# Transformer layer: attention with sinks, output projection, gated feed-forward, final norm

A Trainium2 kernel in raw Bass, and a series of changes to it. Each change is traced through the code, then its result is given.

The kernel runs one layer over 512 rows of 2048 columns in float32 and builds each product with the weights from three products of high and low halves. The sync queue streams weights through four `raw` slots; the Scalar engine writes the high halves `w_hi`, the Vector engine the low halves `w_lo`, and the Tensor engine consumes both. The mixed rows `x_mix[n]` are squared, transposed and spilled to `x_mid`. Gate and up weights pass through the three-slot ring `t_raw` in 176 doubles, four to each of 44 tiles, and each tile goes through `gu_out` to `gu_mid` in DRAM, to be read back in five chunks of eight and one of four for the down projection. Hand-written semaphore counts order the engines, the DMAs and the memory that buffers share.

## The inputs

The reference program's inputs, by name, type and shape:

~~~text
x: float32 [1, 512, 2048]
attn_norm: float32 [1, 2048]
w_in: float32 [1, 2048, 4352]
sinks: float32 [1, 16]
out_norm_a: float32 [1, 1024]
out_norm_b: float32 [1, 1024]
w_out: float32 [1, 2048, 2048]
ffn_norm: float32 [1, 2048]
w_gate: float32 [1, 2048, 5632]
w_up: float32 [1, 2048, 5632]
w_down: float32 [1, 5632, 2048]
final_norm: float32 [2048]
~~~

## The kernel

This version passes the check below. Parts that the changes do not touch are left out, as marked.

~~~python
import numpy as np
import concourse.bass as bass
from concourse import mybir
from concourse.alu_op_type import AluOpType as ALU
ACT = mybir.ActivationFunctionType
AX_X = mybir.AxisListType.X
F32 = mybir.dt.float32
F32R = mybir.dt.float32r
BYTES = 4
P = 128
SEQ = 512
D = 2048
DH = 64
HEADS = 16
D_A = HEADS * DH
D_KV = 2 * DH
IN_COLS = 3 * D_A + D_A + 2 * D_KV
FF = 5632
EPS = 1e-6
NT = SEQ // P
KD = D // P
NC = D // SEQ
PAIRS = HEADS // 2
RING = 4
AHEAD = RING - 1
UNIT = 512
WINDOW = 128
BIG = 1.0e30
FLOOR = 3.0e38
U_KVB = 0
U_PAIR = 8
U_OUT = U_PAIR + 16 * PAIRS
U_DOWN = U_OUT + 64
TILES = FF // P
CHUNK = 8
CHUNKS = (TILES - 4) // CHUNK
U_LAST = U_DOWN + 4 * CHUNK * CHUNKS
G_MIX = 8
G_DOWN = G_MIX + NC
TAKEN_MIX = 4 * G_DOWN
TAKEN_DOWN = TAKEN_MIX + 16 * CHUNKS
DOUBLES = KD // 4
QUAD = 7
HALF = SEQ // 2
RING_T = 3
ALL_T = DOUBLES * TILES
LOOP_G = 6
BANK_Q, BANK_K, BANK_V = 0, 1, 4
BANK_S = (2, 3)
BANK_PT, BANK_O = 5, 7
BANK_G = (0, 4, 6, 1)
BANK_X = (2, 3, 5, 7)
BANK_SET = (BANK_G, BANK_X)
START_SPLITS = ([(0, 0), (0, 1)], [(0, 2)], [(0, 3), (1, 0)], [(1, 1)])
FIRST_SQ = 4 * (NC - 1)
LAST = [(t, n) for n in range(NC) for t in (0, 1)] + [(t, n) for t in (2, 3) for n in range(NC)]
LAST_BANK = (0, 4, 6, 1, 2, 3, 5, 7)
PRODUCTS = [(1, 6, 0, 0), (4, 0, 0, 1), (0, 4, 1, 0), (6, 3, 1, 1), (2, 5, 2, 0), (3, 1, 2, 1), (5, 2, 3, 0)]
BOTH, CROSS, OTHER, SPREAD = 0, 1, 2, 3
S_A = [(3, 2, 0, 0, 512, 768), (2, 3, 0, 0, 384, 384), (0, 3, 384, 0, 128, 0), (1, 2, 0, 0, 256, 128)]
S_B = [(0, 2, 0, 0, 128, 0), (1, 2, 128, 0, 256, 128), (2, 3, 0, 128, 256, 384), (3, 3, 256, 256, 256, 640)]
E_A = {b: (e, k0) for b, _, _, k0, _, e in S_A}
E_B = {b: (e, k0) for b, _, _, k0, _, e in S_B}
PT_A = [[(0, (0, 1, 2, 3), 0)], [(1, (1, 2, 3), 0), (3, (3,), 384)], [(2, (2, 3), 0)]]
PT_B = [[(0, (0, 1), 0), (1, (1, 2), 256)], [(2, (2, 3), 0), (3, (3,), 256)]]
ROUNDS = 10
HEAD = [("A", 0, 0), ("A", 1, 3), ("B", 0, 6), ("B", 1, 8)]
def build(nc, x, attn_norm, w_in, sinks, out_norm_a, out_norm_b, w_out, ffn_norm,
# ... lines 69 to 132 left out
    T_SIZE, RAW_SIZE, S_SIZE = 14336, 9216, 7168
# ... lines 134 to 168 left out
    bank = [nc.alloc_psum_tensor(f"bank{i}", [P, 512], F32) for i in range(8)]
    def sem(name):
        return nc.alloc_semaphore(name)
# ... lines 172 to 176 left out
    xt_ready, xt_hi_done, xt_lo_done = sem("xt_ready"), sem("xt_hi_done"), sem("xt_lo_done")
    sq_done, sq_last_done, total_done, mean_done, inv_done = sem("sq_done"), sem("sq_last_done"), sem("total_done"), sem("mean_done"), sem("inv_done")
    wide_done, rbc_ready, rbc_done = sem("wide_done"), sem("rbc_ready"), sem("rbc_done")
    acc_taken, gains_turned, gains_done = sem("acc_taken"), sem("gains_turned"), sem("gains_done")
# ... lines 181 to 194 left out
    gs_done, silu_done, act_done = sem("gs_done"), sem("silu_done"), sem("act_done")
    x_spilled, x_back = sem("x_spilled"), sem("x_back")
    s_raw_done, s_sum_done, s_hi_done, s_lo_done = sem("s_raw_done"), sem("s_sum_done"), sem("s_hi_done"), sem("s_lo_done")
    t_loaded = [sem(f"t_loaded{r}") for r in range(RING_T)]
    t_sum_done, t_hi_done, t_lo_done, t_used = sem("t_sum_done"), sem("t_hi_done"), sem("t_lo_done"), sem("t_used")
    crossed_done, post_done = sem("crossed_done"), sem("post_done")
    gu_stored = [sem(f"gu_stored{r}") for r in range(2)]
    gu_loaded = [sem(f"gu_loaded{k}") for k in range(CHUNK)]
    neg_gain_done, sign_done = sem("neg_gain_done"), sem("sign_done")
    neg_done, gfin_loaded = sem("neg_done"), sem("gfin_loaded")
# ... lines 205 to 210 left out
    G_ATTN, G_FFN, G_OUT = 0, KD, 2 * KD
    block = nc.Block()
    block.__enter__()
    def col_in(kind, p):
        return {"q": 0, "k": D_A, "v": 2 * D_A, "qb": 3 * D_A}[kind] + p * P
    def ahead(v4, s):
        return (v4, AHEAD) if s == 0 else (v4 + 1, s - 1)
    def x_bank(k):
        return bank[BANK_X[k % 4]]
    def mix_bank(n, q):
        return bank[BANK_SET[n % 2][q]]
    def last_weights(n, k):
        if n == 0:
            return w_hi[:, k, :], w_lo[:, k, :]
        return last_hi[:, 4 * n + k - 4, :], last_lo[:, 4 * n + k - 4, :]
    def mix_act(k):
        return (act_hi[:, k, :], act_lo[:, k, :]) if k < 4 else (act2_hi[:, k - 4, :], act2_lo[:, k - 4, :])
    def with_bank(blocks, i):
        return max(j for j, b in enumerate(blocks) if b[1] == blocks[i][1]) + 1
    def wait_group(eng, group, t, last_unit):
        if t < NT - 1:
            eng.wait_ge(grp_ready, 3 * group + t + 1)
        else:
            eng.wait_ge(w_used, last_unit + 1)
    def half_banks(gj, which):
        return bank[BANK_SET[gj % 2][which]][:, :].rearrange("p (a c) -> p a c", c=HALF)
    def double_loads(r, g, d):
        for dst, w in ((t_raw[r][:, 0:2, :, :], w_gate2), (t_raw[r][:, 7:9, :, :], w_up2)):
            yield (dst.rearrange("p j q c -> p (j q) c"),
                   w[512 * d:512 * (d + 1), bass.ds(g * P, P)].rearrange("(k p) c -> p k c", p=P))
    @block.sync
    def _(sp):
        def load(u4, s, src, first=False):
            if not first:
                sp.wait_ge(w_lo_done, 4 * u4 - 3 + s)
            dst = raw[:, s, :]
            if len(src.shape) == 3:
                dst = dst.rearrange("p (k c) -> p k c", c=P)
            sp.dma_start(dst, src).then_inc(raw_loaded[s], 16)
        def tall(w, j, col):
            return w[512 * j:512 * (j + 1), bass.ds(col, P)].rearrange("(k p) c -> p k c", p=P)
        sp.dma_start(ident[:, :], c_ident).then_inc(ident_loaded, 16)
        for n in range(2 * NC):
            cols = slice(256 * n, 256 * (n + 1))
            sp.dma_start(x_first[:, :, cols], x2[:, cols].rearrange("(t p) c -> p t c", p=P)).then_inc(x_loaded[n], 16)
            if n % 2:
                load(0, n // 2, tall(w_in2, n // 2, 4 * D_A), first=True)
        for j in range(4):
            load(1, j, tall(w_in2, j, 4 * D_A + D_KV))
        with sp.Fori(0, PAIRS) as p:
            for c, kind in enumerate(("q", "k", "v", "qb")):
                for j in range(4):
                    load(U_PAIR // 4 + 4 * p + c, j, tall(w_in2, j, col_in(kind, p)))
        with sp.Fori(0, 2) as g:
            for n in range(NC):
                for k in range(4):
                    load(U_OUT // 4 + 4 * g + n, k, w_out2[bass.ds(g * 512 + P * k, P), 512 * n:512 * (n + 1)])
        for n in range(NC):
            for k in range(8):
                load((U_OUT + 32 + 8 * n + k) // 4, k % 4, w_out2[D_A + P * k:D_A + P * (k + 1), 512 * n:512 * (n + 1)])
        def load_double(i, j):
            r = j % RING_T
            g, d = LOOP_G * i + j // DOUBLES, j % DOUBLES
            loads = list(double_loads(r, g, d))
            sp.wait_ge(t_lo_done, 24 * i + j - 2)
            for dst, src in loads:
                sp.dma_start(dst, src).then_inc(t_loaded[r], 16)
        def store_gu(i, gj):
            dst = gu_mid[bass.ds(LOOP_G * i + gj, 1), :, :].rearrange("o p c -> p (o c)")
            sp.wait_ge(post_done, 4 * (LOOP_G * i + gj) + 4)
            sp.dma_start(dst, gu_out[gj % 2][:, :, :].rearrange("p a c -> p (a c)")).then_inc(gu_stored[gj % 2], 16)
        sp.wait_ge(w_lo_done, U_DOWN)
        for dst, src in double_loads(2, 0, 2):
            sp.dma_start(dst, src).then_inc(t_loaded[2], 16)
        for j in range(3, 8):
            load_double(0, j)
        with sp.Fori(0, 7) as i:
            for j in range(8, 32):
                load_double(i, j)
                if j % 4 == 2:
                    store_gu(i, j // 4 - 2)
        def load_gu(i, k):
            src = gu_mid[bass.ds(8 * i + k, 1), :, :].rearrange("o p c -> p (o c)")
            if isinstance(i, int) and i < 2:
                sp.wait_ge(gu_stored[k % 2], 16 * (4 * i + k // 2 + 1))
            if not (isinstance(i, int) and i == 0):
                sp.wait_ge(act_lo_done, 16 + 8 * (i - 1) + k + 1)
            sp.dma_start(gu_s[k][:, :, :].rearrange("p a c -> p (a c)"), src).then_inc(gu_loaded[k], 16)
        def load_down(i, s):
            n, k = s // 8, s % 8
            load(U_DOWN // 4 + 8 * i + s // 4, s % 4, w_down2[bass.ds(i * 1024 + P * k, P), 512 * n:512 * (n + 1)])
        load_gu(0, 0)
        sp.wait_ge(t_lo_done, ALL_T - 2)
        for s in range(4):
            load_down(0, s)
        for k in (1, 2):
            sp.wait_ge(t_lo_done, ALL_T - 1)
            load_gu(0, k)
        for k in (3, 4):
            sp.wait_ge(t_lo_done, ALL_T)
            load_gu(0, k)
        store_gu(7, 0)
        sp.wait_ge(t_used, ALL_T)
        for k in (5, 6, 7):
            load_gu(0, k)
        sp.wait_ge(x_spilled, 16 * NC)
        for t in range(NT):
            sp.dma_start(x_res[:, t, :], x_mid[P * t:P * (t + 1), :]).then_inc(x_back, 16)
        for s in range(4, 32):
            load_down(0, s)
            if s == 15:
                store_gu(7, 1)
            if 16 <= s < 24:
                load_gu(1, s - 16)
        for r in range(2):
            sp.wait_ge(gu_stored[r], 16 * TILES // 2)
        with sp.Fori(1, CHUNKS - 1) as i:
            for s in range(32):
                load_down(i, s)
                if 8 <= s < 16:
                    load_gu(i + 1, s - 8)
        for s in range(32):
            load_down(CHUNKS - 1, s)
            if 8 <= s < 12:
                load_gu(CHUNKS, s - 8)
        for n in range(NC):
            for k in range(4):
                load(U_LAST // 4 + n, k, w_down2[FF - 512 + P * k:FF - 512 + P * (k + 1), 512 * n:512 * (n + 1)])
        for t in range(NT - 1):
            sp.wait_ge(scaled, t + 1)
            sp.dma_start(out2[P * t:P * (t + 1), :], x_res[:, t, :]).then_inc(stored, 16)
        sp.wait_ge(scaled, NT)
        sp.dma_start(out2[P * (NT - 1):SEQ, 0:D // 2], x_res[:, NT - 1, 0:D // 2]).then_inc(stored, 16)
        sp.wait_ge(stored, 16 * (NT + 1))
    @block.tensor
    def _(pe):
        def three(out_ap, st_hi, st_lo, mv_hi, mv_lo, start, stop):
            nc.tensor.matmul(out_ap, st_hi, mv_hi, start=start, stop=False, skip_group_check=True)
            nc.tensor.matmul(out_ap, st_hi, mv_lo, start=False, stop=False, skip_group_check=True)
            return nc.tensor.matmul(out_ap, st_lo, mv_hi, start=False, stop=stop, skip_group_check=True)
        def turn_x(k):
            if k >= 4:
                pe.wait_ge(xt_lo_done, k - 3)
            b = x_bank(k)
            for t in range(NT):
                mm = nc.tensor.transpose(b[:, P * t:P * (t + 1)], x_first[:, t, P * k:P * (k + 1)], ident[:, :])
            mm.then_inc(xt_ready, 1)
        def turn_mix(n):
            pe.wait_ge(grp_taken, 4 * (G_MIX + n) + 4)
            for q in range(NT):
                b = mix_bank(n, q)
                for t in range(NT):
                    mm = nc.tensor.transpose(b[:, P * t:P * (t + 1)], x_mix[n][:, t, P * q:P * (q + 1)], ident[:, :])
                mm.then_inc(xt_ready, 1)
        def spread_r(wide, count, b):
            pe.wait_ge(wide_done, count)
            for t in range(NT):
                mm = nc.tensor.matmul(bank[b][:, P * t:P * (t + 1)], wide[:, t, :], ident[:, :], start=True, stop=True)
            mm.then_inc(rbc_ready, 1)
        def tall_unit(u4, j, b, hh, hl):
            pe.wait_ge(w_lo_done, 4 * u4 + j + 1)
            for k in range(4):
                ws = slice(P * k, P * (k + 1))
                mm = three(bank[b][:, :], w_hi[:, j, ws], w_lo[:, j, ws], hh[:, 4 * j + k, :], hl[:, 4 * j + k, :],
                           j == 0 and k == 0, j == 3 and k == 3)
            mm.then_inc(w_used, 1)
        def wide_products(t, b, ah, al, k, slot, first, last):
            ts = slice(P * t, P * (t + 1))
            nc.tensor.matmul(b[:, :], ah[:, ts], w_hi[:, slot, :], start=first, stop=False, skip_group_check=True)
            nc.tensor.matmul(b[:, :], ah[:, ts], w_lo[:, slot, :], start=False, stop=False, skip_group_check=True)
            return nc.tensor.matmul(b[:, :], al[:, ts], w_hi[:, slot, :], start=False, stop=last, skip_group_check=True)
# ... lines 382 to 409 left out
        def double(i, j):
            r, gj, d = j % RING_T, j // DOUBLES, j % DOUBLES
            pe.wait_ge(t_lo_done, 24 * i + j + 1)
            for q in range(2):
                sh, sl = s_hi[2 * d + q], s_lo[2 * d + q]
                for ti, si, which, h in PRODUCTS:
                    b = bank[BANK_SET[gj % 2][which]][:, HALF * h:HALF * (h + 1)]
                    mm = three(b, t_hi[r][:, ti, q, :], t_lo[r][:, ti, q, :], sh[:, si, :], sl[:, si, :],
                               d == 0 and q == 0 and h == 0, d == DOUBLES - 1 and q == 1)
            mm.then_inc(t_used, 1)
        def down_unit(i, s):
# ... lines 421 to 425 left out
            for t in range(NT):
                if k == 0 and isinstance(i, int) and i == 0 and n < 2:
                    pe.wait_ge(post_done, 4 * (TILES - 1 + n))
                elif k == 0:
                    pe.wait_ge(grp_taken, 4 * group + t - 7)
# ... lines 431 to 471 left out
        def turn_v():
            for t in range(NT):
                mm = nc.tensor.transpose(bank[BANK_O][:, P * t:P * (t + 1)], proj[0][:, P * t:P * (t + 1)], ident[:, :])
            return mm
# ... lines 476 to 561 left out
        for k in range(8):
# ... lines 563 to 565 left out
            if k == 1:
                pe.wait_ge(gains_loaded, 16)
                nc.tensor.transpose(bank[BANK_Q][:, 0:KD], gain_rows[0:KD, 0:P],
                                    ident[0:KD, 0:KD]).then_inc(gains_turned, 1)
        pe.wait_ge(gains_done, 1)
        for s in range(8):
# ... lines 572 to 579 left out
            if s == 6:
                pe.wait_ge(xt_lo_done, KD)
                spread_r(squares[:, :].rearrange("p (t c) -> p t c", c=P), 1, BANK_PT)
        pe.wait_ge(rbc_done, 1)
# ... lines 584 to 619 left out
        with pe.Fori(0, 7) as i:
            for j in range(8, 32):
                if j % 4 == 0:
                    pe.wait_ge(post_done, 4 * (LOOP_G * i + j // 4 - 1))
                double(i, j)
        for s in range(32):
# ... lines 626 to 649 left out
    def _(act):
        def split(u4, s, wait_slot=True):
            act.wait_ge(raw_loaded[s], 16 * (u4 + 1))
            if wait_slot:
                act.wait_ge(w_used, 4 * u4 + s - 3)
            nc.scalar.activation(w_hi[:, s, :], raw[:, s, :], ACT.Copy).then_inc(w_hi_done, 1)
        def x_high(k):
            act.wait_ge(xt_ready, k + 1)
            nc.scalar.activation(h_hi[:, k, :], x_bank(k)[:, :], ACT.Copy,
                                 scale=gains[:, G_ATTN + k:G_ATTN + k + 1]).then_inc(xt_hi_done, 1)
        def x_square(src, n, out_ap, before):
            for t in range(NT):
                if before + 4 * n + t > 0:
                    act.wait_ge(sq_done, before + 4 * n + t)
                nc.scalar.activation(out_ap, src[:, t, :], ACT.Square,
                                     accum_out=sums[:, t, n:n + 1]).then_inc(sq_done, 1)
        def q_high(kind, src, count, done):
            act.wait_ge(acc_taken, count)
            for h in range(2):
                own = slice(DH * h, DH * (h + 1))
                nc.scalar.activation(q_both[kind][h][own, :], src[own, :], ACT.Copy).then_inc(done, 1)
        def k_high(count, swap):
            act.wait_ge(acc_taken, count)
            for h in range(2):
                own, to = slice(DH * h, DH * (h + 1)), 1 - h if swap else h
                nc.scalar.activation(k_both["A"][h][DH * to:DH * (to + 1), :], proj[1][own, :],
                                     ACT.Copy).then_inc(ka_hi_done, 1)
        def exps(a, h, blocks, i0):
# ... lines 678 to 688 left out
            if kind == "B":
                nc.scalar.activation(sink_exp[:, 4 * h - 8:4 * h - 4], low[:, 4 * h:4 * h + 4], ACT.Exp,
                                     bias=sink[:, bass.ds(2 * a + h - 2, 1)], scale=1.0).then_inc(sink_done, 1)
        def pt_high(a, h, r):
            kind, _, r0 = HEAD[h]
            n = P * sum(len(q) for _, q, _ in (PT_A if kind == "A" else PT_B)[r])
            act.wait_ge(pt_ready, ROUNDS * a + r0 + r + 1)
            if not (isinstance(a, int) and a == 0 and r0 + r < 2):
                act.wait_ge(pv_done, ROUNDS * a + r0 + r - 1)
            nc.scalar.activation(pt_hi[:, (r0 + r) % 2, 0:n], bank[BANK_PT][:, 0:n], ACT.Copy).then_inc(pt_hi_done, 1)
# ... lines 699 to 705 left out
        def o_square(a, j):
            act.wait_ge(o_taken, 4 * a + 2 * j + 2)
            if not (isinstance(a, int) and a == 0 and j == 0):
                act.wait_ge(sq_added, 2 * a + j)
            nc.scalar.activation(squares[:, :], o_t[:, bass.ds(PAIRS * j + a, 1), :].rearrange("p o c -> p (o c)"),
                                 ACT.Square).then_inc(o_sq_done, 1)
# ... lines 712 to 767 left out
        def pair(p, a):
            for s in range(16):
# ... lines 770 to 780 left out
                if s == 2 and a is None:
                    kv_high(0)
        act.dma_start(gain_rows[0:KD, 0:P], attn_norm[0, :].rearrange("(k p) -> k p", p=P)).then_inc(gains_loaded, 16)
        act.wait_ge(gains_done, 1)
        for n in range(NC):
# ... lines 786 to 793 left out
        for dst, src in ((dist, c_dist), (lnm, c_lnm), (band, c_band), (slope, c_slope), (sink, sinks[0, :].partition_broadcast(P))):
            act.dma_start(dst[:, :], src).then_inc(consts_loaded, 16)
        for src, r0, n in ((ffn_norm, 0, KD), (out_norm_a, KD, PAIRS), (out_norm_b, KD + PAIRS, PAIRS)):
            act.dma_start(gain_rows[r0:r0 + n, P:2 * P], src[0, :].rearrange("(k p) -> k p", p=P)).then_inc(gains_loaded, 16)
        for s in range(3, 8):
            split(*ahead(s // 4, s % 4))
# ... lines 800 to 803 left out
        pair(1, 0)
        with act.Fori(2, 5) as p:
            pair(p, p - 1)
        kv_high(1)
        with act.Fori(5, PAIRS) as p:
            pair(p, p - 1)
        def act_high(g, k):
            act.wait_ge(o_taken, (14, 30, 16, 32)[g])
            if g == 3:
                act.wait_ge(ssq_ready, 1)
            dst = act_hi if g < 3 else act2_hi
            nc.scalar.activation(dst[:, k, :], o_t[:, 4 * g + k, :], ACT.Copy,
                                 scale=gains[:, G_OUT + 4 * g + k:G_OUT + 4 * g + k + 1]).then_inc(act_hi_done, 1)
        def s_high(j):
            act.wait_ge(s_sum_done, 3 * (j + 1))
            nc.scalar.activation(s_hi[j][:, :, :].rearrange("p a c -> p (a c)"),
                                 s_raw[:, 2:9, :].rearrange("p a c -> p (a c)"), ACT.Copy).then_inc(s_hi_done, 1)
        def s_gained(j):
            n, q = j // 2, j % 2
            k = 4 * n + q
            act.wait_ge(xt_ready, KD + k + 3)
            if j > 0:
                act.wait_ge(s_lo_done, j)
# ... lines 827 to 831 left out
        def mix_taken(n):
            act.wait_ge(grp_taken, 4 * (G_MIX + n) + 4)
            x_square(x_mix[n], n, junk[:, :], FIRST_SQ)
            act.dma_start(x_mid[:, 512 * n:512 * (n + 1)].rearrange("(t p) c -> p t c", p=P), x_mix[n][:, :, :]).then_inc(x_spilled, 16)
        def t_high(i, j):
            r = j % RING_T
            act.wait_ge(t_sum_done, 2 * (24 * i + j) + 2)
            if not (isinstance(i, int) and i == 0 and j < RING_T):
                act.wait_ge(t_used, 24 * i + j - 2)
            nc.scalar.activation(t_hi[r][:, :, :, :].rearrange("p a q c -> p (a q c)"),
                                 t_raw[r][:, 1:8, :, :].rearrange("p a q c -> p (a q c)"), ACT.Copy).then_inc(t_hi_done, 1)
        def cross(i, gj):
            b = half_banks(gj, CROSS)
            act.wait_ge(t_used, 4 * (LOOP_G * i + gj) + 4)
            if not (isinstance(i, int) and i == 0 and gj == 0):
                act.wait_ge(post_done, 4 * (LOOP_G * i + gj) - 2)
            nc.scalar.activation(crossed[:, 0:2, :], b, ACT.Copy).then_inc(crossed_done, 1)
            nc.scalar.activation(crossed[:, 2, :], b[:, 0, :], ACT.Copy).then_inc(crossed_done, 1)
# ... lines 850 to 859 left out
                        for n in range(NC):
                            act.dma_start(x_mix[n][:, :, :],
                                          x2[:, 512 * n:512 * (n + 1)].rearrange("(t p) c -> p t c", p=P)).then_inc(x_again[n], 16)
                    attend(s, PAIRS - 1)
                    if s == 1:
                        q_high("B", proj[1], 4 * PAIRS + 2, qb_hi_done)
                if g == 1 and s == 0:
                    o_lower(PAIRS - 1, 3)
                    o_square(PAIRS - 1, 1)
                if g == 1 and s == 0:
                    act_high(1, 3)
                if s >= 13:
                    act_high(g + 1, s - 13)
        for n in range(NC):
            for k in range(8):
                if 8 * n + k + AHEAD < 32:
                    split(U_OUT // 4 + 8 + 2 * n + (k + AHEAD) // 4, (k + AHEAD) % 4)
                if n == 0 and k == 0:
                    act_high(2, 3)
                if n == 0 and k < 4:
                    act_high(3, k)
                if n == 0:
                    continue
                if k == 1:
                    mix_taken(n - 1)
                if k == 3:
                    s_gained(2 * n - 2)
                if k == 4:
                    s_high(2 * n - 2)
                if k == 5:
                    s_gained(2 * n - 1)
                if k == 6:
                    s_high(2 * n - 1)
                if n == 3 and k == 3:
                    act.wait_ge(x_spilled, 48)
                    act.wait_ge(y_done, 16)
                    act.wait_ge(sq_done, FIRST_SQ + 12)
                    act.wait_ge(xt_ready, KD + 12)
                    for r in range(2):
                        for dst, src in double_loads(r, 0, r):
                            act.dma_start(dst, src).then_inc(t_loaded[r], 16)
        t_high(0, 0)
        t_high(0, 1)
        mix_taken(NC - 1)
        act.wait_ge(w_used, U_DOWN)
        t_high(0, 2)
        s_gained(6)
        s_high(6)
        s_gained(7)
        s_high(7)
        for j in range(3, 8):
            t_high(0, j)
            if j == 6:
                cross(0, 0)
        with act.Fori(0, 7) as i:
            for j in range(8, 32):
                t_high(i, j)
                if j % 4 == 2:
                    cross(i, j // 4 - 1)
        def silu(i, k):
            act.wait_ge(gs_done, 8 * i + k + 1)
            nc.scalar.activation(gu_s[k][:, 0, :], gu_s[k][:, 0, :], ACT.Silu).then_inc(silu_done, 1)
        def down_high(i, k):
            act.wait_ge(act_done, 8 * i + k + 1)
            if isinstance(i, int) and i == 0:
                act.wait_ge(t_used, ALL_T - 2)
            else:
                act.wait_ge(w_used, U_DOWN + 32 * (i - 1) + 24 + k + 1)
            nc.scalar.activation(down_hi[:, k, :], gu_s[k][:, 0, :], ACT.Copy).then_inc(act_hi_done, 1)
        def ahead_down(i, s):
            split(U_DOWN // 4 + 8 * i + (s + AHEAD) // 4, (s + AHEAD) % 4)
        def down(i, next_tiles):
            first = isinstance(i, int) and i == 0
            for s in range(32):
                ahead_down(i, s)
# ... lines 935 to 958 left out
        down(0, CHUNK)
        with act.Fori(1, CHUNKS - 1) as i:
            down(i, CHUNK)
        down(CHUNKS - 1, 4)
        def squares_of(m0, count):
            for m in range(m0, m0 + count):
                t, n = LAST[m]
                act.wait_ge(grp_taken, TAKEN_DOWN + m + 1)
                act.wait_ge(sq_done, FIRST_SQ + 16 + m)
                nc.scalar.activation(junk[:, :], x_res[:, t, 512 * n:512 * (n + 1)], ACT.Square,
                                     accum_out=sums[:, t, n:n + 1]).then_inc(sq_done, 1)
        split(U_LAST // 4, AHEAD)
        done = 0
# ... lines 972 to 985 left out
    def _(dve):
        def split(u4, s):
            dve.wait_ge(w_hi_done, 4 * u4 + s + 1)
            nc.vector.tensor_tensor(w_lo[:, s, :], raw[:, s, :], w_hi[:, s, :].bitcast(F32), ALU.subtract).then_inc(w_lo_done, 1)
        def x_low(k):
            dve.wait_ge(xt_hi_done, k + 1)
            nc.vector.scalar_tensor_tensor(h_lo[:, k, :], x_bank(k)[:, :], gains[:, G_ATTN + k:G_ATTN + k + 1],
                                           h_hi[:, k, :].bitcast(F32), ALU.mult, ALU.subtract).then_inc(xt_lo_done, 1)
        def low_half(dst, src, hi, q, count, done):
            dve.wait_ge(q, count)
            nc.vector.tensor_tensor(dst, src, hi.bitcast(F32), ALU.subtract).then_inc(done, 1)
        def q_low(kind, src, q, count, done):
            dve.wait_ge(q, count)
            for h in range(2):
                own, other = slice(DH * h, DH * (h + 1)), slice(DH * (1 - h), DH * (2 - h))
                b = q_both[kind][h]
                nc.vector.tensor_tensor(b[other, :], src[own, :], b[own, :].bitcast(F32), ALU.subtract).then_inc(done, 1)
        def row_means(count):
            dve.wait_ge(sq_done, FIRST_SQ + 16 * (count - 1))
            nc.vector.tensor_reduce(total[:, :], sums[:, :, :], AX_X, ALU.add).then_inc(total_done, 1)
            dve.wait_ge(total_done, count)
            nc.vector.tensor_scalar(mean[:, 0:NT], total[:, :], 1.0 / D, EPS, ALU.mult, ALU.add).then_inc(mean_done, 1)
        def widen_r(wide, scale):
            for t in range(NT):
                ins = nc.vector.tensor_scalar(wide[:, t, :], ones[:, :], scale[:, t:t + 1], None, ALU.mult)
            ins.then_inc(wide_done, 1)
        def take(dst, b, factor, used):
            dve.wait_ge(w_used, used)
            nc.vector.scalar_tensor_tensor(dst, bank[b][:, :], factor, r_bc[:, :], ALU.mult, ALU.mult).then_inc(acc_taken, 1)
        def set_bias(a, h):
            kind, odd, _ = HEAD[h]
# ... lines 1017 to 1021 left out
        def lows(a, h, blocks, i0):
# ... lines 1023 to 1032 left out
            if kind == "B":
                dve.wait_ge(low_done, 16 * a + 4 * h + 4)
                four = low[:, 4 * h:4 * h + 4]
                nc.vector.tensor_scalar(four, four, neg_sink[:, bass.ds(2 * a + h - 2, 1)], None, ALU.min).then_inc(sunk, 1)
        def denominators(a, h):
            four = slice(4 * h, 4 * h + 4)
# ... lines 1039 to 1044 left out
        def pt_low(a, h, r):
            kind, _, r0 = HEAD[h]
            n = P * sum(len(q) for _, q, _ in (PT_A if kind == "A" else PT_B)[r])
            buf = (r0 + r) % 2
            low_half(pt_lo[:, buf, 0:n], bank[BANK_PT][:, 0:n], pt_hi[:, buf, 0:n], pt_hi_done, ROUNDS * a + r0 + r + 1, pt_lo_done)
        def take_o(a, h):
            odd = HEAD[h][1]
            own = slice(DH * odd, DH * (odd + 1))
            dve.wait_ge(o_low_done, 4 * a + h + 1)
            nc.vector.tensor_tensor(o_t[own, bass.ds(PAIRS * (h // 2) + a, 1), :].rearrange("p o c -> p (o c)"),
                                    bank[BANK_O][own, :], o_low[own, :], ALU.add).then_inc(o_taken, 1)
# ... lines 1056 to 1107 left out
        def pair(p, a):
            u = U_PAIR + 16 * p
            for s in range(16):
# ... lines 1111 to 1140 left out
                if s == 15 and a is None:
                    dve.wait_ge(gains_turned, 2)
                    nc.vector.tensor_copy(gains[:, KD:2 * KD + 2 * PAIRS], bank[BANK_PT][:, 0:KD + 2 * PAIRS]).then_inc(gains_done, 1)
                    dve.wait_ge(gains_done, 2)
                    nc.vector.tensor_scalar(neg_gain[:, :], gains[:, G_FFN:G_FFN + KD], -1.0, None, ALU.mult).then_inc(neg_gain_done, 1)
        for kind in "AB":
            for h in range(2):
                rest = slice(DH * (1 - h), DH * (2 - h))
                nc.vector.memset(k_lo[kind][h][rest, :].bitcast(F32), 0.0).then_inc(k_rest_zero, 1)
        dve.wait_ge(gains_turned, 1)
        nc.vector.tensor_copy(gains[:, 0:KD], bank[BANK_Q][:, 0:KD]).then_inc(gains_done, 1)
        dve.wait_ge(gains_done, 1)
        for n in range(NC):
# ... lines 1154 to 1184 left out
        def act_low(g, k):
            dst, hi = (act_lo, act_hi) if g < 3 else (act2_lo, act2_hi)
            dve.wait_ge(act_hi_done, 4 * g + k + 1)
            nc.vector.scalar_tensor_tensor(dst[:, k, :], o_t[:, 4 * g + k, :],
                                           gains[:, G_OUT + 4 * g + k:G_OUT + 4 * g + k + 1],
                                           hi[:, k, :].bitcast(F32), ALU.mult, ALU.subtract).then_inc(act_lo_done, 1)
# ... lines 1191 to 1198 left out
        def add_mix(n):
            for t in range(NT):
                wait_group(dve, G_MIX + n, t, U_OUT + 32 + 8 * n + 7)
                xt = x_mix[n][:, t, :]
                nc.vector.scalar_tensor_tensor(xt, mix_bank(n, t)[:, :], inv[:, 4 + t:5 + t], xt, ALU.mult, ALU.add).then_inc(grp_taken, 1)
# ... lines 1204 to 1211 left out
        def s_sums(j):
            dve.wait_ge(s_raw_done, 5 * (j + 1))
            nc.vector.tensor_tensor(s_raw[:, 3:5, :], s_raw[:, 1:9:7, :], s_raw[:, 0:1, :].broadcast_to([P, 2, HALF]), ALU.add).then_inc(s_sum_done, 1)
            nc.vector.tensor_tensor(s_raw[:, 5:7, :], s_raw[:, 7:9, :], s_raw[:, 0:2, :], ALU.subtract).then_inc(s_sum_done, 1)
            dve.wait_ge(s_sum_done, 3 * j + 2)
            nc.vector.scalar_tensor_tensor(s_raw[:, 7, :], s_raw[:, 8, :], -1.0, s_raw[:, 7, :], ALU.mult, ALU.subtract).then_inc(s_sum_done, 1)
        def s_low(j):
            dve.wait_ge(s_hi_done, j + 1)
            nc.vector.tensor_tensor(s_lo[j][:, :, :], s_raw[:, 2:9, :], s_hi[j][:, :, :].bitcast(F32), ALU.subtract).then_inc(s_lo_done, 1)
        def t_sums(i, j):
            r = j % RING_T
            x = t_raw[r][:, :, :, :].rearrange("p a q c -> p a (q c)")
            dve.wait_ge(t_loaded[r], 32 * (8 * i + j // RING_T + 1))
            nc.vector.tensor_tensor(x[:, 2:6, :].rearrange("p (a b) c -> p a b c", b=2),
                                    x[:, 0:9:8, :].unsqueeze(2).broadcast_to([P, 2, 2, HALF]),
                                    x[:, 1:8:6, :].unsqueeze(1).broadcast_to([P, 2, 2, HALF]), ALU.add).then_inc(t_sum_done, 1)
            nc.vector.tensor_tensor(x[:, 6, :], x[:, 7, :], x[:, 1, :], ALU.subtract).then_inc(t_sum_done, 1)
        def t_low(i, j):
            r = j % RING_T
            dve.wait_ge(t_hi_done, 24 * i + j + 1)
            nc.vector.tensor_tensor(t_lo[r][:, :, :, :].rearrange("p a q c -> p (a q c)"),
                                    t_raw[r][:, 1:8, :, :].rearrange("p a q c -> p (a q c)"),
                                    t_hi[r][:, :, :, :].rearrange("p a q c -> p (a q c)").bitcast(F32), ALU.subtract).then_inc(t_lo_done, 1)
        def post_first(i, gj):
            g, z, b = LOOP_G * i + gj, gu_out[gj % 2], half_banks(gj, BOTH)
            dve.wait_ge(t_used, 4 * g + 4)
            dve.wait_ge(crossed_done, 2 * g + 2)
            if not (isinstance(i, int) and i == 0 and gj < 2):
                dve.wait_ge(gu_stored[gj % 2], 16 * (3 * i + gj // 2))
            nc.vector.tensor_tensor(z[:, 0:4:3, :], b, crossed[:, 0:2, :], ALU.subtract).then_inc(post_done, 1)
            nc.vector.tensor_tensor(z[:, 1:3, :], b, crossed[:, 1:3, :], ALU.add).then_inc(post_done, 1)
        def post_second(i, gj):
            g, z = LOOP_G * i + gj, gu_out[gj % 2]
            dve.wait_ge(post_done, 4 * g + 2)
            nc.vector.tensor_tensor(z[:, 1:3, :], half_banks(gj, OTHER), z[:, 1:3, :], ALU.add).then_inc(post_done, 1)
            dve.wait_ge(post_done, 4 * g + 3)
            nc.vector.tensor_tensor(z[:, 1:3, :], half_banks(gj, SPREAD)[:, 0:1, :].broadcast_to([P, 2, HALF]), z[:, 1:3, :],
                                    ALU.add).then_inc(post_done, 1)
        for k in range(4):
# ... lines 1251 to 1281 left out
                if n == 0 and k < 4:
                    act_low(3, k)
                if n == 0 and k == 4:
                    add_a(NC - 1)
                    dve.wait_ge(y_done, 16)
                if n == 0:
                    continue
                if k == 0:
                    add_mix(n - 1)
                if k == 3:
                    s_sums(2 * n - 2)
                if k == 4:
                    s_low(2 * n - 2)
                if k == 5:
                    s_sums(2 * n - 1)
                if k == 6:
                    s_low(2 * n - 1)
        t_sums(0, 0)
        t_sums(0, 1)
        t_low(0, 0)
        t_low(0, 1)
        add_mix(NC - 1)
        t_sums(0, 2)
        s_sums(6)
        t_low(0, 2)
        s_low(6)
        s_sums(7)
        t_sums(0, 3)
        s_low(7)
        row_means(2)
        t_low(0, 3)
        t_sums(0, 4)
        dve.wait_ge(inv_done, 3)
        nc.vector.tensor_copy(r2_sign[:, 0:2], inv[:, 0:2]).then_inc(sign_done, 1)
        nc.vector.tensor_scalar(r2_sign[:, 2:4], inv[:, 2:4], -1.0, None, ALU.mult).then_inc(sign_done, 1)
        dve.wait_ge(sign_done, 2)
        dve.wait_ge(x_spilled, 16 * NC)
        widen_r(r2_wide, r2_sign)
        t_sums(0, 5)
        t_low(0, 4)
        dve.wait_ge(rbc_ready, 2)
        nc.vector.tensor_copy(r2_bc[:, :], bank[BANK_X[3]][:, :]).then_inc(rbc_done, 1)
        t_sums(0, 6)
        t_low(0, 5)
        t_sums(0, 7)
        t_low(0, 6)
        post_first(0, 0)
        with dve.Fori(0, 7) as i:
            for j in range(8, 32):
                t_sums(i, j)
                t_low(i, j - 1)
                if j % 4 == 0:
                    post_second(i, j // 4 - 2)
                if j % 4 == 3:
                    post_first(i, j // 4 - 1)
        t_low(7, 7)
        post_second(7, 0)
        def gate_scaled(i, k):
            dve.wait_ge(gu_loaded[k], 16 * (i + 1))
            nc.vector.tensor_tensor(gu_s[k][:, 0, :], gu_s[k][:, 0, :], r2_bc[:, :], ALU.mult).then_inc(gs_done, 1)
        def gate_times_up(i, k):
            dve.wait_ge(silu_done, 8 * i + k + 1)
            nc.vector.tensor_tensor(gu_s[k][:, 0, :], gu_s[k][:, 0, :], gu_s[k][:, 1, :], ALU.mult).then_inc(act_done, 1)
        def down_low(i, k):
            low_half(down_lo[:, k, :], gu_s[k][:, 0, :], down_hi[:, k, :], act_hi_done, 16 + 8 * i + k + 1, act_lo_done)
        def ahead_down(i, s):
            split(U_DOWN // 4 + 8 * i + (s + AHEAD) // 4, (s + AHEAD) % 4)
        def add_down(i, n, t):
            cols = slice(512 * n, 512 * (n + 1))
            wait_group(dve, G_DOWN + 4 * i + n, t, U_DOWN + 32 * i + 8 * n + 7)
            nc.vector.scalar_tensor_tensor(x_res[:, t, cols], mix_bank(n, t)[:, :], r2_sign[:, t:t + 1], x_res[:, t, cols],
                                           ALU.mult, ALU.add).then_inc(grp_taken, 1)
        def down(i, next_tiles):
            first = isinstance(i, int) and i == 0
            for s in range(32):
                ahead_down(i, s)
                if s == 0 and not first:
                    down_low(i, CHUNK - 1)
                if first and s + 4 < CHUNK:
                    gate_scaled(0, s + 4)
                if first and s + 3 < CHUNK:
                    gate_times_up(0, s + 3)
                if first and s + 2 < CHUNK:
                    down_low(0, s + 2)
# ... lines 1366 to 1394 left out
        down(0, CHUNK)
        with dve.Fori(1, CHUNKS - 1) as i:
            down(i, CHUNK)
        down(CHUNKS - 1, 4)
# ... lines 1399 to 1411 left out
        def finish_mean(t, squares_done):
            dve.wait_ge(sq_done, FIRST_SQ + 16 + squares_done)
            nc.vector.tensor_reduce(total[:, t:t + 1], sums[:, t, :], AX_X, ALU.add).then_inc(total_done, 1)
            dve.wait_ge(total_done, 3 + t)
            nc.vector.tensor_scalar(mean[:, t:t + 1], total[:, t:t + 1], 1.0 / D, EPS, ALU.mult, ALU.add).then_inc(mean_done, 1)
        def finish_rows(t):
            dve.wait_ge(inv_done, 4 + t)
            nc.vector.scalar_tensor_tensor(x_res[:, t, :], x_res[:, t, :], inv[:, t:t + 1], g_fin[:, :],
                                           ALU.mult, ALU.mult).then_inc(scaled, 1)
# ... lines 1421 to 1450 left out
        def invert(count, cols):
            pool.wait_ge(mean_done, count)
            nc.gpsimd.tensor_tensor(inv[:, cols], mean[:, cols], half[:, cols], ALU.pow).then_inc(inv_done, 1)
        def scale_rows(a, h):
            pool.wait_ge(inv_den_done, 4 * a + h + 1)
            nc.gpsimd.tensor_tensor(tick[:, 16 + h:17 + h], half[:, 0:1], half[:, 0:1], ALU.add)
            for b, _, _, _, keys, e in (S_A if HEAD[h][0] == "A" else S_B):
                row = probs[h % 2][:, e:e + keys]
                nc.gpsimd.tensor_scalar(row, row, inv_den[:, 4 * h + b:4 * h + b + 1], 1.0, ALU.mult, ALU.mult).then_inc(p_ready, 1)
        def add_squares(a, j):
            s = sq_sum["AB"[j]][:, :]
            pool.wait_ge(o_sq_done, 2 * a + j + 1)
            nc.gpsimd.tensor_tensor(s, s, squares[:, :], ALU.add).then_inc(sq_added, 1)
        def attend(a):
            if not (isinstance(a, int) and a == 0):
                add_squares(a - 1, 1)
            scale_rows(a, 0)
            scale_rows(a, 1)
            scale_rows(a, 2)
            scale_rows(a, 3)
            add_squares(a, 0)
# ... lines 1472 to 1487 left out
def constants():
# ... lines 1489 to 1497 left out
    slope = np.tile(np.concatenate([s[0::2], s[1::2]])[None, :], (P, 1)).astype(np.float32)
    return {"c_dist": dist, "c_lnm": lnm, "c_band": band, "c_slope": np.ascontiguousarray(slope),
            "c_ident": np.eye(P, dtype=np.float32)}
INPUTS = ["x", "attn_norm", "w_in", "sinks", "out_norm_a", "out_norm_b", "w_out", "ffn_norm",
          "w_gate", "w_up", "w_down", "final_norm"]
def kernel(**inputs):
# ... lines 1504 to 1509 left out
    for name, a in given.items():
        arrays[f"in_{name}"] = a
        args[name] = nc.dram_tensor(f"in_{name}", a.shape, mybir.dt.from_np(a.dtype), kind="ExternalInput").ap()
    args["x_mid"] = nc.dram_tensor("x_mid", (SEQ, D), F32, kind="Internal").ap()
    args["gu_mid"] = nc.dram_tensor("gu_mid", (TILES, P, 2 * SEQ), F32, kind="Internal").ap()
    args["out"] = nc.dram_tensor("out_x", (1, SEQ, D), F32, kind="ExternalOutput").ap()
# ... lines 1516 to 1519 left out
~~~

## The check

Each version is built for the chip and then run in the instruction-level simulator with its race detector on. The run must end, and the outputs must be finite and agree with the reference within bounds. A version can fail by a data race (a PSUM bank conflict among them), a semaphore race, a deadlock, NaN or inf, wrong values, a read of memory that it has not written, or a refusal by the build. The simulator fills memory that was never written with NaN and refuses most reads of bytes that still belong to an earlier tile.

## Change 1, to the kernel above

~~~diff
--- before.py
+++ after.py
@@ -318,7 +318,7 @@
             sp.dma_start(x_res[:, t, :], x_mid[P * t:P * (t + 1), :]).then_inc(x_back, 16)
         for s in range(4, 32):
             load_down(0, s)
-            if s == 15:
+            if s == 8:
                 store_gu(7, 1)
             if 16 <= s < 24:
                 load_gu(1, s - 16)
@@ -1315,7 +1315,6 @@
         nc.vector.tensor_copy(r2_sign[:, 0:2], inv[:, 0:2]).then_inc(sign_done, 1)
         nc.vector.tensor_scalar(r2_sign[:, 2:4], inv[:, 2:4], -1.0, None, ALU.mult).then_inc(sign_done, 1)
         dve.wait_ge(sign_done, 2)
-        dve.wait_ge(x_spilled, 16 * NC)
         widen_r(r2_wide, r2_sign)
         t_sums(0, 5)
         t_low(0, 4)
~~~

The change issues `store_gu(7, 1)` after `load_down(0, 8)` instead of after `load_down(0, 15)`, and drops the Vector engine's wait on `x_spilled` before `widen_r`. Two things are to be checked: whether every spill from memory that `r2_wide` shares has finished before `widen_r` writes it, and whether `post_done` can reach the count for `store_gu(7, 1)` with no load later than `load_down(0, 8)`.

`mix_taken(n)` squares `x_mix[n]` and then starts a DMA from it to `x_mid` that adds 16 to `x_spilled`. The fourth spill, from `x_mix[3]`, is issued after `t_high(0, 1)`, and its end shows only as `x_spilled` 64. `widen_r` reads `ones` and `r2_sign`, so the removed wait guards the bytes that it writes, and its count of 64 takes in that fourth spill.

What the Vector engine still learns of `x_spilled` comes through `act.wait_ge(x_spilled, 48)`, behind which the first `t_loaded` counts are raised. `row_means(2)` waits for `sq_done` 28, and `inv_done` 3 and `sign_done` 2 follow. These report squares and arithmetic, never the DMA. With 48 known and 64 needed, `widen_r` writes `r2_wide` over `x_mix[3]` with nothing holding it behind the spill's read. That is a data race.

`store_gu(7, 1)` waits for 4 * 43 + 4 = 176 of `post_done`. `post_first` and `post_second` wait on `t_used`, `crossed_done`, `gu_stored` and `post_done`, so their own waits name no weight load. The race stands regardless.

Verdict: it fails with a data race.

Result: the version failed with a data race.

~~~text
RaceCondition: Single-core race (core 0)
WRITE(r2_wide_144) without proper synchronization with prior op READ(x_mix3_109) that updates x_spilled to 64, but this WRITE only waited on x_spilled >= 48. The prior op is SDMA packets on HWDGE queue of Activation (qActDynamicHW) engines 0,1,2,3,4,5,6,7,8,9,10,11,12,13,14,15 (#20 on engine 0).
Prior Instruction I-8362 : ACT DMACopy out=[dt.float32@x_mid_set+1536:[[2048, 128], [262144, 4], [1, 512]]] in=[dt.float32@x_mix3_109_set:[[2048, 128], [512, 4], [1, 512]]] queue=qActDynamicHW mode=Copy oob_is_err=True cce_op=AluOpType.bypass single_packet=False ant_dge_precooked=True  update:S[x_spilled]+=16
[cut]
~~~

## Change 2, to the kernel above

This one passes the check and is taken as given; a later change starts from it.

~~~diff
--- before.py
+++ after.py
@@ -322,8 +322,6 @@
                 store_gu(7, 1)
             if 16 <= s < 24:
                 load_gu(1, s - 16)
-        for r in range(2):
-            sp.wait_ge(gu_stored[r], 16 * TILES // 2)
         with sp.Fori(1, CHUNKS - 1) as i:
             for s in range(32):
                 load_down(i, s)
~~~

## Change 3, to the kernel above

~~~diff
--- before.py
+++ after.py
@@ -290,12 +290,11 @@
                 if j % 4 == 2:
                     store_gu(i, j // 4 - 2)
         def load_gu(i, k):
-            src = gu_mid[bass.ds(8 * i + k, 1), :, :].rearrange("o p c -> p (o c)")
-            if isinstance(i, int) and i < 2:
-                sp.wait_ge(gu_stored[k % 2], 16 * (4 * i + k // 2 + 1))
+            sp.wait_ge(gu_stored[k % 2], 16 * (4 * i + k // 2 + 1))
             if not (isinstance(i, int) and i == 0):
                 sp.wait_ge(act_lo_done, 16 + 8 * (i - 1) + k + 1)
-            sp.dma_start(gu_s[k][:, :, :].rearrange("p a c -> p (a c)"), src).then_inc(gu_loaded[k], 16)
+            sp.dma_start(gu_s[k][:, :, :].rearrange("p a c -> p (a c)"),
+                         gu_mid[bass.ds(8 * i + k, 1), :, :].rearrange("o p c -> p (o c)")).then_inc(gu_loaded[k], 16)
         def load_down(i, s):
             n, k = s // 8, s % 8
             load(U_DOWN // 4 + 8 * i + s // 4, s % 4, w_down2[bass.ds(i * 1024 + P * k, P), 512 * n:512 * (n + 1)])
~~~

The change makes every `load_gu` wait on `gu_stored`, loop iterations included, and forms the `gu_mid` address after the waits instead of before them. Two things are to be checked: whether the sync engine's registers suffice for the loop's wait counts and addresses in this order, and whether each count `16 * (4 * i + k // 2 + 1)` covers the tile read and is reached by `store_gu`.

In the loop, `load_gu(i + 1, k)` now needs three values made from the counter: the `gu_stored` count, the `act_lo_done` count and the `gu_mid` address. Each is formed and used before the next. The old order held the address across the `act_lo_done` wait. `load_down`, in the same loop and untouched, still holds the address of `w_down2` while `load` waits on `w_lo_done`. The most alive at once does not grow, so the sync engine needs no further register. The counter does not move between wait and issue, so the address is the same.

Tile t = 8 * i + k has parity k % 2, and its store is number t // 2 + 1 on that semaphore, which is the count `16 * (4 * i + k // 2 + 1)`. `post_first` waits for the previous store of its parity before it refills `gu_out`, so later stores cannot fill an earlier count. The loop asks for 320 at most, and tile 43 asks for 352. Both stand within the `16 * TILES // 2` = 352 already awaited ahead of the loop, so none of the new waits can block.

Verdict: it passes the check.

Result: the version passed the check.

## Change 4, on top of change 2

~~~diff
--- before.py
+++ after.py
@@ -291,8 +291,7 @@
                     store_gu(i, j // 4 - 2)
         def load_gu(i, k):
             src = gu_mid[bass.ds(8 * i + k, 1), :, :].rearrange("o p c -> p (o c)")
-            if isinstance(i, int) and i < 2:
-                sp.wait_ge(gu_stored[k % 2], 16 * (4 * i + k // 2 + 1))
+            sp.wait_ge(gu_stored[k % 2], 16 * (4 * i + k // 2 + 1))
             if not (isinstance(i, int) and i == 0):
                 sp.wait_ge(act_lo_done, 16 + 8 * (i - 1) + k + 1)
             sp.dma_start(gu_s[k][:, :, :].rearrange("p a c -> p (a c)"), src).then_inc(gu_loaded[k], 16)
@@ -318,7 +317,7 @@
             sp.dma_start(x_res[:, t, :], x_mid[P * t:P * (t + 1), :]).then_inc(x_back, 16)
         for s in range(4, 32):
             load_down(0, s)
-            if s == 15:
+            if s == 8:
                 store_gu(7, 1)
             if 16 <= s < 24:
                 load_gu(1, s - 16)
@@ -891,8 +890,6 @@
                 if n == 3 and k == 3:
                     act.wait_ge(x_spilled, 48)
                     act.wait_ge(y_done, 16)
-                    act.wait_ge(sq_done, FIRST_SQ + 12)
-                    act.wait_ge(xt_ready, KD + 12)
                     for r in range(2):
                         for dst, src in double_loads(r, 0, r):
                             act.dma_start(dst, src).then_inc(t_loaded[r], 16)
@@ -1313,7 +1310,6 @@
         nc.vector.tensor_copy(r2_sign[:, 0:2], inv[:, 0:2]).then_inc(sign_done, 1)
         nc.vector.tensor_scalar(r2_sign[:, 2:4], inv[:, 2:4], -1.0, None, ALU.mult).then_inc(sign_done, 1)
         dve.wait_ge(sign_done, 2)
-        dve.wait_ge(x_spilled, 16 * NC)
         widen_r(r2_wide, r2_sign)
         t_sums(0, 5)
         t_low(0, 4)
~~~

The change makes every `load_gu` wait on `gu_stored`, moves `store_gu(7, 1)` to `s == 8`, and drops the `sq_done`, `xt_ready` and (before `widen_r`) `x_spilled` waits. Two things are to be checked: whether all readers of memory shared with `t_raw[0]` and `t_raw[1]` finish before the Scalar queue's `double_loads`, and whether spills from memory shared with `r2_wide` finish before `widen_r` writes it.

Ahead of `double_loads`, the version it starts from waits for three kinds of reader of `x_mix[0]` to `x_mix[2]`: spills (`x_spilled` 48), squares (`sq_done` 24) and transposes (`xt_ready` 28). Only the first stays, with `y_done` 16, which the Vector engine has already awaited before its first `add_mix`. `mix_taken(2)` queues four Squares over `x_mix[2]`; the last waits for `sq_done` 23 and raises it to 24. The spill behind them does not wait for that Square, so `x_spilled` 48 says nothing of it.

The Scalar queue's own order does not help. The Trainium skill's page "PSUM — Partial Sum Buffer" says that a sequencer waits for earlier engine instructions to be dispatched, not to complete. A load into `t_raw[0]` or `t_raw[1]`, whose memory those counts guard, thus overwrites `x_mix[2]` unordered with its last Square, a data race. The `xt_ready` 28 of the last transposes is no longer awaited there either: `s_gained(4)` waits for 27.

`widen_r` is a second fault: the spill of `x_mix[3]` ends at `x_spilled` 64, and only 48 reaches the Vector engine. It is met later, because `t_sums(0, 0)` needs these loads first.

Verdict: it fails with a data race.

Result: the version failed with a data race.

~~~text
RaceCondition: Single-core race (core 0)
WRITE(t_raw0_130) without proper synchronization with prior op READ(x_mix2_108) which is Activation instruction #645, but this WRITE is only synchronized with Activation instructions through #644. The current op is SDMA packets on HWDGE queue of Activation (qActDynamicHW) engines 0,1,2,3,4,5,6,7,8,9,10,11,12,13,14,15 (#16 on engine 0).
Prior Instruction I-8340 : ACT Activation wait:S[sq_done]>=23 out=[dt.float32@junk_142_set:[[512, 128], [1, 512]], dt.float32@sums_57_set+14:[[16, 128], [1, 1]]] in=[dt.float32@x_mix2_108_set+1536:[[2048, 128], [1, 512]], 0, 1, 0] func=ActivationFunctionType.Square  update:S[sq_done]++1
[cut]
~~~
